# A change to a kernel

A Trainium2 kernel in Tile. Each change is traced through the code before it is run; then its result is given, and at the end why.

## The inputs

From the reference program:

~~~python
D_MODEL = 2048
BATCH = 1
SEQ = 256
DEPTH = 1
DIFF_HEADS = 8
DIFF_QK_DIM = 64
DIFF_V_DIM = 2 * DIFF_QK_DIM
DIFF_DIM = DIFF_HEADS * DIFF_V_DIM
Q_BLOCK = 128
RWKV_HEADS = 16
RWKV_HEAD_DIM = 64
RWKV_DIM = RWKV_HEADS * RWKV_HEAD_DIM
DECAY_LORA = 64
AAA_LORA = 64
GATE_LORA = 160
RWKV_IN = 3 * RWKV_DIM + 2 * DECAY_LORA + 2 * AAA_LORA + GATE_LORA
N_MEM = 256
MEM_HEADS = 4
MEM_HEAD_DIM = 256
MEM_DIM = MEM_HEADS * MEM_HEAD_DIM
N_BRANCH = 3
BRANCH_DIM = 1024
D_FF = 5632
CONV_WIDTH = 3
N_IN = 3 * DIFF_DIM + RWKV_IN + MEM_DIM + N_BRANCH * D_MODEL
NORM_EPS = 1e-6
LNX_EPS = 64e-5
kernel_name = "hybrid_diffattn_rwkv7_memxattn_convglu_encoder"
_first_inputs = setup_inputs
_narrow_inputs = setup_inputs
~~~

The reference program's inputs, by name, type and shape:

~~~text
x: float32 [1, 256, 2048]
mem: float32 [1, 256, 2048]
attn_norm_g: float32 [1, 2048]
w_in: float32 [1, 2048, 13728]
diff_qk_g: float32 [1, 2, 2, 64]
diff_lambda: float32 [1, 4, 64]
diff_subln_g: float32 [1, 128]
rwkv_mu: float32 [1, 2, 3488]
rwkv_w0: float32 [1, 2, 1024]
rwkv_w2: float32 [1, 2, 64, 1024]
rwkv_a0: float32 [1, 2, 1024]
rwkv_a2: float32 [1, 2, 64, 1024]
rwkv_g2: float32 [1, 160, 1024]
rwkv_k_k: float32 [1, 1024]
rwkv_k_a: float32 [1, 1024]
rwkv_r_k: float32 [1, 16, 64]
rwkv_lnx_g: float32 [1, 1024]
rwkv_lnx_b: float32 [1, 1024]
mem_norm_g: float32 [1, 2048]
w_mem_kv: float32 [1, 2048, 2048]
mem_qk_g: float32 [1, 2, 256]
w_branch: float32 [1, 3, 1024, 2048]
w_out: float32 [1, 2048, 2048]
ffn_norm_g: float32 [1, 2048]
w_ffn_up: float32 [1, 2048, 11264]
ffn_conv_w: float32 [1, 3, 5632]
ffn_conv_b: float32 [1, 5632]
w_ffn_down: float32 [1, 5632, 2048]
~~~

## The kernel

This version passes the check below. Parts that the changes do not touch are left out, as marked.

~~~python
import math
import numpy as np
import concourse.bass as bass
import concourse.tile as tile
from concourse import mybir
F32 = mybir.dt.float32
F32R = mybir.dt.float32r
AF = mybir.ActivationFunctionType
ALU = mybir.AluOpType
AX = mybir.AxisListType
P = 128
S = 256
D = 2048
KT = 16
DFF = 5632
NF = DFF // P
LAM_INIT = 0.8 - 0.6 * math.exp(-0.3 * 0)
KAPPA = math.exp(-0.5)
EPS = 1e-6
LNX_EPS = 64e-5
CH = 64
NCH = S // CH
VEC = {}
# ... lines 24 to 30 left out
    _n += _w
NVEC = _n
CST = {}
_n = 0
for _name, _w in (("ident", 128), ("bones", 128), ("ones", 128), ("maskf", 128), ("maskb", 128), ("pmask", 2)):
    CST[_name] = (_n, _n + _w)
    _n += _w
NCST = _n
class Kernel:
    def __init__(self, tc, ctx, A, out, dbg=None):
        self.tc, self.nc, self.ctx, self.A, self.out, self.dbg = tc, tc.nc, ctx, A, out, dbg
        self.side = [[], []]
        self.credit, self.rate = 0.0, 1.7
        self.credit0, self.rate0 = 0.0, 1.6
        self.rate1 = 1.4
        self.n = self.nyield = 0
    def nm(self, s):
        self.n += 1
        return f"{s}_{self.n}"
    def spawn(self, gen, queue=0):
        self.side[queue].append(gen)
    def step(self, queue):
        if self.side[queue]:
            self.nyield += queue
            try:
                next(self.side[queue][0])
            except StopIteration:
                self.side[queue].pop(0)
    def pump(self, k=1):
        self.credit0 += self.rate0 * self.PSTEP / 8
        while self.credit0 >= 1:
            self.credit0 -= 1
            self.step(0)
        self.credit += self.rate * self.PSTEP / 8
        while self.credit >= 1:
            self.credit -= 1
            self.step(1)
    def drain(self):
        while self.side[0] or self.side[1]:
            self.step(0)
            self.step(1)
    def wsplit(self, src, ncol=2048, step=1024):
        nc = self.nc
        parts = []
        for h in range(0, ncol, 1024):
            w = min(1024, ncol - h)
            hi = self.pw.tile([P, 1024], F32R, tag="wh", bufs=self.NWH, name=self.nm("wh"))
            lo = self.pw.tile([P, 1024], F32R, tag="wl", bufs=self.NWL, name=self.nm("wl"))
            raw = self.pw.tile([P, 1024], F32, tag="wr", bufs=self.NWR, name=self.nm("wr"))
            self.wdma = nc.sync.dma_start(out=raw[:, :w], in_=src[:, h:h + w])
            for a in range(0, w, step):
                b = min(w, a + step)
                nc.scalar.activation(hi[:, a:b], raw[:, a:b], AF.Copy)
                nc.vector.tensor_tensor(lo[:, a:b], raw[:, a:b], hi[:, a:b].bitcast(F32), ALU.subtract)
            parts.append((hi, lo, w))
        return parts
    def mmps(self):
        return self.pp.tile([P, 512], F32, tag="mm", bufs=self.NMM, name=self.nm("mm"))
    def sdps(self):
        return self.pp.tile([P, 512], F32, tag="sd", bufs=self.NSD, name=self.nm("sd"))
    def mm(self, out, lhsT, rhs, start, stop, pin=False):
        ins = self.nc.tensor.matmul(out, lhsT, rhs, start=start, stop=stop, skip_group_check=True)
        if self.ORDER or pin:
            self.tc.keep_in_program_order(ins)
    def transpose(self, out, in_, pin=False):
        ins = self.nc.tensor.transpose(out, in_, self.c("ident"))
        if self.ORDER or pin:
            self.tc.keep_in_program_order(ins)
    def fm_part(self, ps, hi, lo, act, kt0, n, first, last):
        for i in range(n):
            a = act(kt0 + i)
            self.mm(ps, hi[:, i, :], a, first and i == 0, False)
            self.mm(ps[:, 0:256], lo[:, i, :], a[:, 0:256], False, last and i == n - 1)
            if i % self.PSTEP == self.PSTEP - 1:
                self.pump()
    def fm_block(self, srcs, act, pumps=1):
        ps = self.mmps()
        kt = 0
        total = sum(n for _, n in srcs) // P
        for src, ncol in srcs:
            for hi, lo, w in self.wsplit(src, ncol):
                n = w // P
                self.fm_part(ps, hi[:, :w].rearrange("p (k m) -> p k m", m=P), lo[:, :w].rearrange("p (k m) -> p k m", m=P),
                             act, kt, n, kt == 0, kt + n == total)
                kt += n
        return ps
    def fm_sum(self, ps, out):
        nc = self.nc
        t = self.pe.tile([P, 256], F32, tag="ev", bufs=self.NEV, name=self.nm("ev"))
        nc.scalar.activation(t, ps[:, 256:512], AF.Copy)
        nc.vector.tensor_tensor(out, ps[:, 0:256], t, ALU.add)
    def ev(self):
        return self.pe.tile([P, 256], F32, tag="ev", bufs=self.NEV, name=self.nm("ev"))
    def tm_group(self, srcs, act, before=None):
        pss = [self.mmps(), self.mmps()]
        kt = 0
# ... lines 127 to 145 left out
    def rsqrt(self, out, v, scale, eps, shape):
        nc = self.nc
        m = self.ev() if shape[1] == 256 else self.ps1.tile(shape, F32, tag=f"rs{shape[1]}", bufs=4, name=self.nm("rsm"))
        nc.vector.tensor_scalar(m, v, scale, eps, ALU.mult, ALU.add)
        r = self.ev() if shape[1] == 256 else self.ps1.tile(shape, F32, tag=f"rs{shape[1]}", bufs=4, name=self.nm("rsr"))
        nc.scalar.activation(r, m, AF.Sqrt)
        nc.vector.reciprocal(r, r)
        t = self.ev() if shape[1] == 256 else self.ps1.tile(shape, F32, tag=f"rs{shape[1]}", bufs=4, name=self.nm("rst"))
        nc.vector.tensor_tensor(t, r, r, ALU.mult)
        nc.vector.tensor_tensor(t, t, m, ALU.mult)
        nc.vector.tensor_scalar(t, t, -0.5, 1.5, ALU.mult, ALU.add)
        nc.vector.tensor_tensor(out, r, t, ALU.mult)
    def v(self, name, i=0, n=1):
        a, _ = VEC[name]
        return self.vec[:, a + i:a + i + n]
    def c(self, name):
        a, b = CST[name]
        return self.cst[:, a:b]
    def build(self):
        nc, tc, A, ctx = self.nc, self.tc, self.A, self.ctx
        self.NWR, self.NWH, self.NWL, self.NMM, self.NSD, self.NEV = 3, 3, 3, 3, 3, 4
        pool = lambda name, side="left", **k: tc.tile_pool(name=name, bufs=1, side=side, reuse_waits="tile", **k)
        self.pp = ctx.enter_context(tc.tile_pool(name="pp", bufs=1, space=bass.MemoryType.PSUM))
        self.pd = ctx.enter_context(tc.tile_pool(name="pd", bufs=1, space=bass.MemoryType.DRAM))
        p0 = ctx.enter_context(pool("p0"))
        self.pw = self.pe = p0
        self.ps1 = p0
        self.vec = p0.tile([P, NVEC], F32, name="vec")
        self.cst = p0.tile([P, NCST], F32, name="cst")
        self.o_dram = {}
        for name in ("mem", "diff", "rwkv"):
            self.o_dram[name] = self.pd.tile([P, 8, S], F32, name=f"o_{name}")
        self.xhl = p0.tile([P, KT, 512], F32R, tag="xhl", name="xhl")
        xact = lambda kt: self.xhl[:, kt, :]
        self.lwT = p0.tile([P, S], F32, name="lwT")
        self.laT = p0.tile([P, S], F32, name="laT")
        self.lgT = p0.tile([P, 2, S], F32, name="lgT")
        self.c0 = p0.tile([P, 28], F32, name="c0")
# ... lines 184 to 188 left out
        memhl = [self.rw.tile([P, 2, 512], F32R, tag="u4", bufs=self.NU4, name=self.nm("memhl")) for _ in range(8)]
        mact = lambda kt: memhl[kt // 2][:, kt % 2, :]
        mraw = [self.a4(f"mraw{q}").rearrange("p (k t) -> p k t", t=256) for q in range(4)]
        xraw = [self.rw.tile([P, 8, 256], F32, tag="u8", bufs=2, name=self.nm("xraw")) for _ in range(2)]
        nc.scalar.dma_start(out=self.vec, in_=A["vecs"])
        def x_load():
            for k in range(0, KT, 4):
                with self.tc.issue_after(self.wdma.ins):
                    nc.sync.dma_start(out=xraw[k // 8][:, k % 8:k % 8 + 4, :], in_=A["xT"][:, k:k + 4, :])
                for _ in range(2):
                    yield
        def mem_load(kt):
            if kt < 4 and kt % 2 == 0:
                nc.sync.dma_start(out=mraw[0][:, kt:kt + 2, :], in_=A["memT"][:, kt:kt + 2, :])
            elif kt % 4 == 0:
                nc.sync.dma_start(out=mraw[kt // 4], in_=A["memT"][:, kt:kt + 4, :])
            if kt == 4:
                nc.sync.dma_start(out=self.cst, in_=A["csts"])
        def mem_split(kt):
            mem_load(kt)
            src, dst = mraw[kt // 4][:, kt % 4, :], mact(kt)
            nc.scalar.activation(dst[:, 0:256], src, AF.Identity, scale=self.v("mem_g", kt))
            nc.vector.scalar_tensor_tensor(dst[:, 256:512], src, self.v("mem_g", kt), dst[:, 0:256].bitcast(F32), ALU.mult, ALU.subtract)
# ... lines 212 to 224 left out
        self.mrstd = p0.tile([P, 2], F32, name="mrstd")
        macc = self.rw.tile([P, 512], F32, tag="t2", bufs=8, name="macc")[:, 0:256]
        xacc = self.rw.tile([P, 512], F32, tag="t2", bufs=8, name="xacc")[:, 0:256]
        def mstat():
            yield from sumsq(macc, mraw)
            for _ in range(5):
                yield
            ssm = self.sdps()
            for th in range(2):
                self.mm(ssm[:, th * 2:th * 2 + 2], macc[:, th * P:(th + 1) * P], self.c("ones")[:, 0:2], True, True, th == 0)
            self.rsqrt(self.mrstd, ssm[:, 0:4:2], 1.0 / D, EPS, [P, 2])
        def xnorm():
# ... lines 237 to 241 left out
            rstd = p0.tile([P, S], F32, tag="rstdb", name="xrstd")
            self.rsqrt(rstd, ssx[:, 0:256], 1.0 / D, EPS, [P, S])
            yield
            for kt in range(KT):
                t = self.ev()
                nc.vector.scalar_tensor_tensor(t, xraw[kt // 8][:, kt % 8, :], self.v("attn_g", kt), rstd, ALU.mult, ALU.mult)
                nc.scalar.activation(self.xhl[:, kt, 0:256], t, AF.Copy)
                nc.vector.tensor_tensor(self.xhl[:, kt, 256:512], t, self.xhl[:, kt, 0:256].bitcast(F32), ALU.subtract)
                yield
        self.ready = mstat()
# ... lines 252 to 254 left out
        self.mem_kv(mact, 1)
        nc.vector.tensor_tensor(self.c0, self.v("mu0", 0, 28), self.v("mu1", 0, 28), ALU.add)
        nc.vector.tensor_scalar(self.c0, self.c0, -1.0, 1.0, ALU.mult, ALU.add)
        while self.xn in self.side[0]:
            self.step(0)
        self.rate0 = 1.2
        self.lora(xact)
        self.setup_rwkv()
        self.rwkv_cols(xact, 0)
        self.mem_q(xact, 0)
        self.mem_q(xact, 1)
        self.diff_group(xact, 0)
        self.rwkv_cols(xact, 1)
        self.diff_group(xact, 1)
        self.rate0 = self.rate1
        self.rwkv_cols(xact, 2)
        print("left0", len(self.side[0]))
        while self.side[0]:
            self.step(0)
        atctx.close()
        px = ctx.enter_context(pool("px"))
        acc = px.tile([P, KT, S], F32, name="acc")
        brctx = ExitStack()
        pb = brctx.enter_context(pool("pb"))
        def load_o(name):
            ohl = []
            for k in range(0, 8, 2):
                raw = pb.tile([P, 2, S], F32, tag="oraw", bufs=2, name=self.nm("oraw"))
                nc.scalar.dma_start(out=raw, in_=self.o_dram[name][:, k:k + 2, :])
                o = pb.tile([P, 2, 512], F32R, tag="ohl", bufs=4, name=self.nm("ohl"))
                nc.scalar.activation(o[:, :, 0:256], raw, AF.Copy)
                nc.vector.tensor_tensor(o[:, :, 256:512], raw, o[:, :, 0:256].bitcast(F32), ALU.subtract)
                ohl.append(o)
            return ohl
        def branch(name, n):
            ohl = None
            for bp in range(8):
                sig = []
                for j in range(2):
                    ps = self.fm_block([(A["w_gate"][n, 2 * bp + j], 2048)], xact)
                    s = self.ev()
                    self.fm_sum(ps, s)
                    nc.scalar.activation(s, s, AF.Sigmoid)
                    sig.append(s)
                if ohl is None:
                    ohl = load_o(name)
                parts = self.wsplit(A["w_br"][n, bp])
                for j in range(2):
                    hi, lo, w = parts[j]
                    ps = self.mmps()
                    self.fm_part(ps, hi.rearrange("p (k m) -> p k m", m=P), lo.rearrange("p (k m) -> p k m", m=P),
                                 lambda kt: ohl[kt // 2][:, kt % 2, :], 0, 8, True, True)
                    b = 2 * bp + j
                    t = self.ev()
                    self.fm_sum(ps, t)
                    if name == "mem":
                        nc.gpsimd.tensor_tensor(acc[:, b, :], t, sig[j], ALU.mult)
                        continue
                    nc.vector.tensor_tensor(t, t, sig[j], ALU.mult)
                    if name == "diff":
                        nc.gpsimd.tensor_tensor(acc[:, b, :], acc[:, b, :], t, ALU.add)
                    else:
                        nc.vector.tensor_tensor(t, acc[:, b, :], t, ALU.add)
                        z = zhl[b // 2][:, b % 2, :]
                        nc.scalar.activation(z[:, 0:256], t, AF.Copy)
                        nc.vector.tensor_tensor(z[:, 256:512], t, z[:, 0:256].bitcast(F32), ALU.subtract)
        branch("mem", 2)
        self.rwkv_cols(xact, 3)
        branch("diff", 0)
        print("left", len(self.side[1]), self.nyield)
        self.drain()
        rwctx.close()
        zctx = ExitStack()
        pz = zctx.enter_context(pool("pz", side="right"))
        zhl = [pz.tile([P, 2, 512], F32R, name=f"zhl{i}") for i in range(8)]
        branch("rwkv", 1)
        x1hl = p0.tile([P, KT, 512], F32R, tag="xhl", name="x1hl")
        zact = lambda kt: zhl[kt // 2][:, kt % 2, :]
        sacc = pz.tile([P, S], F32, name="sacc")
        xr = None
        for b in range(16):
            if b % 2 == 0:
                xr = pb.tile([P, 2, S], F32, tag="oraw", bufs=2, name=self.nm("xr"))
                nc.scalar.dma_start(out=xr, in_=A["xT"][:, b:b + 2, :])
            ps = self.fm_block([(A["w_out"][b], 2048)], zact)
            t = self.ev()
            self.fm_sum(ps, t)
            x1 = acc[:, b, :]
            nc.vector.tensor_tensor(x1, t, xr[:, b % 2, :], ALU.add)
            nc.scalar.activation(x1hl[:, b, 0:256], x1, AF.Identity, scale=self.v("ffn_g", b))
            nc.vector.scalar_tensor_tensor(x1hl[:, b, 256:512], x1, self.v("ffn_g", b), x1hl[:, b, 0:256].bitcast(F32), ALU.mult, ALU.subtract)
            sq = sacc if b == 0 else self.ev()
            nc.scalar.activation(sq, x1, AF.Square)
# ... lines 348 to 351 left out
        rstd = p0.tile([P, S], F32, tag="rstdb", name="frstd")
# ... lines 353 to 356 left out
        ahl = [pa.tile([P, 512], F32R, name=f"ahl{f}") for f in range(NF)]
# ... lines 358 to 383 left out
    ORDER = False
    def sdma(self, out, in_):
        self.nc.gpsimd.dma_start(out=out, in_=in_)
    def a4(self, name):
        return self.at.tile([P, 1024], F32, tag="a4", bufs=6, name=self.nm(name))
    def a2(self, name):
        return self.at.tile([P, 512], F32, tag="a2", bufs=4, name=self.nm(name))
    def mem_kv(self, mact, g):
        nc, A = self.nc, self.A
# ... lines 393 to 405 left out
        while self.ready in self.side[0]:
# ... lines 407 to 410 left out
        self.kv.append((kmT, vm))
    def mem_q(self, xact, g):
        nc, A = self.nc, self.A
        pss = self.tm_group([A["w_mq"][g, q] for q in range(4)], xact)
        qt = self.a2x4("qtok")
        for th in range(2):
            nc.scalar.activation(qt[:, th, :], pss[th], AF.Copy)
        self.spawn(self.mem_attn(g, qt, *self.kv[g]))
    def a2x4(self, name):
        return self.a4(name).rearrange("p (h c) -> p h c", h=2)
    def mem_norm(self, kt, kT, gain, gscale, rstd=None):
        nc = self.nc
        ss = self.ps1.tile([P, 4], F32, tag="ss4", bufs=2, name=self.nm("ss4"))
# ... lines 424 to 429 left out
        rs = self.ps1.tile([P, 4], F32, tag="ss4r", bufs=2, name=self.nm("ss4r"))
# ... lines 431 to 437 left out
        gt = self.ps1.tile([P, 2], F32, tag="gt2", bufs=2, name=self.nm("gt2"))
# ... lines 439 to 448 left out
    def mem_attn(self, g, qt, kT, vm):
# ... lines 450 to 452 left out
        E, PT = {}, {}
        def scores(h):
            ps = self.sdps()
            for qh in range(2):
                for dh in range(2):
                    self.mm(ps[:, qh * 256:(qh + 1) * 256], qT[:, h * 2 + dh, qh * P:(qh + 1) * P], kT[:, h * 2 + dh, :], dh == 0, dh == 1)
            mx = self.ps1.tile([P, 2], F32, tag="mx", bufs=4, name=self.nm("mx"))
            nc.vector.tensor_reduce(mx, ps.rearrange("p (q m) -> p q m", q=2), AX.X, ALU.max, negate=True)
            e = E[h] = self.a2("e").rearrange("p (q m) -> p q m", q=2)
            sm = self.ps1.tile([P, 2], F32, tag="mx", bufs=4, name=self.nm("sm"))
            for qh in range(2):
                nc.scalar.activation(e[:, qh, :], ps[:, qh * 256:(qh + 1) * 256], AF.Exp, bias=mx[:, qh:qh + 1], accum_out=sm[:, qh:qh + 1])
            nc.vector.reciprocal(sm, sm)
            for qh in range(2):
                nc.vector.tensor_scalar(e[:, qh, :], e[:, qh, :], sm[:, qh:qh + 1], None, ALU.mult)
        def turn(h):
            ps = self.sdps()
            for mh in range(2):
                for qh in range(2):
                    self.transpose(ps[:, mh * 256 + qh * P:mh * 256 + (qh + 1) * P], E[h][:, qh, mh * P:(mh + 1) * P])
            PT[h] = self.a2("pT").rearrange("p (q m) -> p q m", q=2)
            nc.scalar.activation(PT[h], ps.rearrange("p (q m) -> p q m", q=2), AF.Copy)
        def values(h):
            ps = self.sdps()
            for vh in range(2):
                for mh in range(2):
                    self.mm(ps[:, vh * 256:(vh + 1) * 256], vm[:, mh, h * 256 + vh * P:h * 256 + (vh + 1) * P], PT[h][:, mh, :], mh == 0, mh == 1)
            o = self.a2("o").rearrange("p (q m) -> p q m", q=2)
            nc.scalar.activation(o, ps.rearrange("p (q m) -> p q m", q=2), AF.Copy)
            hh = g * 2 + h
            self.sdma(out=self.o_dram["mem"][:, hh * 2:hh * 2 + 2, :], in_=o)
        scores(0)
        yield
        scores(1)
        yield
        yield
        turn(0)
        yield
        values(0)
        turn(1)
        yield
        values(1)
        yield
    def diff_group(self, xact, g):
        nc, A = self.nc, self.A
        if g == 0:
            self.dist = self.at.tile([P, 2, 256], F32, name="dist")
            with self.tc.issue_after(self.wdma.ins):
                nc.sync.dma_start(out=self.dist, in_=A["dist"])
            lamb = self.at.tile([P, 256], F32, name="lamb")
            with self.tc.issue_after(self.wdma.ins):
                nc.sync.dma_start(out=lamb, in_=A["lam"].partition_broadcast(P))
            pr = self.at.tile([P, 128], F32, name="lampr")
            lv = lamb.rearrange("p (a b c) -> p a b c", a=2, b=2)
            nc.vector.tensor_tensor(pr.rearrange("p (a c) -> p a c", a=2), lv[:, :, 0, :], lv[:, :, 1, :], ALU.mult)
            l2 = self.at.tile([P, 2], F32, name="lam2")
            nc.vector.tensor_reduce(l2, pr.rearrange("p (a c) -> p a c", a=2), AX.X, ALU.add)
            nc.scalar.activation(l2, l2, AF.Exp)
            self.lam = self.at.tile([P, 1], F32, name="lam")
            nc.vector.tensor_tensor(self.lam, l2[:, 0:1], l2[:, 1:2], ALU.subtract)
            nc.vector.tensor_scalar(self.lam, self.lam, LAM_INIT, None, ALU.add)
            self.dqg = self.at.tile([P, 1], F32, name="dqg")
            nc.vector.tensor_scalar(self.dqg, self.v("dq"), 0.125, None, ALU.mult)
            self.dsg = self.at.tile([P, 1], F32, name="dsg")
            nc.vector.tensor_scalar(self.dsg, self.v("subln"), 1.0 - LAM_INIT, None, ALU.mult)
        tok = []
        trs = []
        for i in range(3):
            pss = self.tm_group([A["w_diff"][g, i, q] for q in range(4)], xact)
            t = self.a2x4("dtok")
            for th in range(2):
                nc.scalar.activation(t[:, th, :], pss[th], AF.Copy)
            tok.append(t)
            if i < 2:
                tT = self.a4("dT").rearrange("p (h t) -> p h t", t=256)
                trs.append(tT)
                self.spawn(self.diff_norm(t, tT, self.dqg if i == 0 else self.v("dk")))
        self.spawn(self.diff_attn(g, trs[0], trs[1], tok[2]))
    def diff_norm(self, t, tT, gain):
        nc = self.nc
        ss = self.ps1.tile([P, 16], F32, tag="ss16", bufs=2, name=self.nm("ss16"))
        for th in range(2):
            sq = self.a2("sq")
            nc.scalar.activation(sq, t[:, th, :], AF.Square)
            nc.vector.tensor_reduce(ss[:, th * 8:(th + 1) * 8], sq.rearrange("p (h c) -> p h c", c=64), AX.X, ALU.add)
        yield
        rs = self.ps1.tile([P, 16], F32, tag="ss16", bufs=2, name=self.nm("rs16"))
# ... lines 540 to 552 left out
    def diff_attn(self, g, qT, kT, vt):
        nc = self.nc
        E, PT = {}, {}
        O = self.a4("do")
        ov = O.rearrange("p (u v) -> p u v", v=P)
        def scores(h):
            slope = 2.0 ** (-8.0 * (g * 4 + h + 1) / 8.0)
            es, rcs, pss = [], [], []
            for m in range(2):
                ps = self.sdps()
                for qh in range(2):
                    self.mm(ps[:, qh * 256:(qh + 1) * 256], qT[m * 64:(m + 1) * 64, h, qh * P:(qh + 1) * P], kT[m * 64:(m + 1) * 64, h, :], True, True)
                pss.append(ps)
            for m in range(2):
                e = self.a2("e").rearrange("p (q m) -> p q m", q=2)
                nc.vector.scalar_tensor_tensor(e, self.dist, -slope, pss[m].rearrange("p (q m) -> p q m", q=2), ALU.mult, ALU.add)
                mx = self.ps1.tile([P, 2], F32, tag="mx", bufs=4, name=self.nm("mx"))
                nc.vector.tensor_reduce(mx, e, AX.X, ALU.max, negate=True)
                sm = self.ps1.tile([P, 2], F32, tag="sm", bufs=4, name=self.nm("sm"))
                for qh in range(2):
                    nc.scalar.activation(e[:, qh, :], e[:, qh, :], AF.Exp, bias=mx[:, qh:qh + 1], accum_out=sm[:, qh:qh + 1])
                es.append(e)
                rcs.append(sm)
            for m in range(2):
                nc.vector.reciprocal(rcs[m], rcs[m])
                if m == 1:
                    nc.vector.tensor_scalar(rcs[m], rcs[m], self.lam, None, ALU.mult)
            for qh in range(2):
                nc.vector.tensor_scalar(es[1][:, qh, :], es[1][:, qh, :], rcs[1][:, qh:qh + 1], None, ALU.mult)
                nc.vector.scalar_tensor_tensor(es[0][:, qh, :], es[0][:, qh, :], rcs[0][:, qh:qh + 1], es[1][:, qh, :], ALU.mult, ALU.subtract)
            E[h] = es[0]
        def turn(h):
            ps = self.sdps()
            for kh in range(2):
                for qh in range(2):
                    self.transpose(ps[:, kh * 256 + qh * P:kh * 256 + (qh + 1) * P], E[h][:, qh, kh * P:(kh + 1) * P])
            PT[h] = self.a2("pT").rearrange("p (q m) -> p q m", q=2)
            nc.scalar.activation(PT[h], ps.rearrange("p (q m) -> p q m", q=2), AF.Copy)
        def values(h):
            ps = self.sdps()
            for qh in range(2):
                for kh in range(2):
                    self.mm(ps[:, qh * P:(qh + 1) * P], PT[h][:, kh, qh * P:(qh + 1) * P], vt[:, kh, h * P:(h + 1) * P], kh == 0, kh == 1)
            nc.scalar.activation(O[:, h * 256:(h + 1) * 256], ps[:, 0:256], AF.Copy)
        scores(0)
        yield
        scores(1)
        yield
        turn(0)
        yield
        scores(2)
        yield
        values(0)
        turn(1)
        yield
        scores(3)
        yield
        values(1)
        turn(2)
        yield
        values(2)
        yield
        turn(3)
        yield
        values(3)
        ss = self.ps1.tile([P, 8], F32, tag="oss", bufs=2, name=self.nm("oss"))
        for i in range(2):
            sq = self.a2("osq")
            nc.scalar.activation(sq, O[:, i * 512:(i + 1) * 512], AF.Square)
            nc.vector.tensor_reduce(ss[:, i * 4:(i + 1) * 4], sq.rearrange("p (u v) -> p u v", v=P), AX.X, ALU.add)
        yield
        rs = self.ps1.tile([P, 8], F32, tag="oss", bufs=2, name=self.nm("ors"))
        self.rsqrt(rs, ss, 1.0 / 128, EPS, [P, 8])
        nc.vector.tensor_tensor(ov, ov, rs.unsqueeze(2).broadcast_to([P, 8, P]), ALU.mult)
        yield
        yield
# ... lines 629 to 637 left out
    def shift(self, ps, idx, out):
        nc = self.nc
        p = self.ev()
        self.fm_sum(ps, p)
        nc.scalar.activation(out, p, AF.Identity, scale=self.c0[:, idx:idx + 1])
        nc.vector.scalar_tensor_tensor(out[:, 1:256], p[:, 0:255], self.v("mu0", idx), out[:, 1:256], ALU.mult, ALU.add)
        nc.vector.scalar_tensor_tensor(out[:, 0:255], p[:, 1:256], self.v("mu1", idx), out[:, 0:255], ALU.mult, ALU.add)
    def lora(self, xact):
        nc, A = self.nc, self.A
        outs = [self.lwT, self.laT, self.lgT[:, 0, :], self.lgT[:, 1, :]]
        for i in range(4):
            ps = self.fm_block([(A["w_lora"][i], 2048)], xact)
            self.shift(ps, 24 + i, outs[i])
            if i == 0:
                nc.scalar.activation(outs[0], outs[0], AF.Tanh)
            if i >= 2:
                nc.scalar.activation(outs[i], outs[i], AF.Sigmoid)
    def setup_rwkv(self):
        nc = self.nc
        self.scanm = self.rw.tile([P, 512], F32, name="scanm")
        nc.gpsimd.memset(self.scanm, 1.0)
        nc.gpsimd.memset(self.scanm.rearrange("p (a t) -> p a t", t=CH)[:, :, 0:1], 0.0)
    def u4(self, name):
        return self.rw.tile([P, 1024], F32, tag="u4", bufs=self.NU4, name=self.nm(name))
    def t2(self, name):
        return self.rw.tile([P, 512], F32, tag="t2", bufs=8, name=self.nm(name))
    def s1(self, name):
        return self.rw.tile([P, 256], F32, tag="s1", bufs=7, name=self.nm(name))
    def rwkv_cols(self, xact, qd):
        nc, A = self.nc, self.A
        r, k, v = [self.rw.tile([P, 2, S], F32, tag="r2", bufs=3, name=self.nm("rkv")) for _ in range(3)]
        for i, dst in ((1, k), (0, r), (2, v)):
            for b in range(2):
                ps = self.fm_block([(A["w_rkv"][qd, i * 2 + b], 2048)], xact)
                self.shift(ps, i * 8 + qd * 2 + b, dst[:, b, :])
        self.spawn(self.rwkv(qd, r, k, v), 1)
    def rwkv(self, qd, r, k, v):
        nc, A = self.nc, self.A
        DV, GP, AC, PE = nc.vector, nc.gpsimd, nc.scalar, nc.tensor
        blk = lambda b: qd * 2 + b
        flat = lambda t: t.rearrange("p b t -> p (b t)")
        ch = lambda t: t.rearrange("p b (c t) -> p (b c) t", t=CH)
        n2 = lambda t: t.rearrange("p (b t) -> p b t", b=2)
        kk, sq = n2(self.t2("kk")), n2(self.t2("sq"))
        for b in range(2):
            DV.tensor_scalar(kk[:, b, :], k[:, b, :], self.v("k_k", blk(b)), None, ALU.mult)
        AC.activation(sq, kk, AF.Square)
        ps = self.sdps()
        for b in range(2):
            self.mm(ps[:, b * 256:(b + 1) * 256], self.c("bones"), sq[:, b, :], True, True)
        AC.activation(flat(sq), ps, AF.Sqrt)
        DV.tensor_scalar(flat(sq), flat(sq), 1e-12, None, ALU.max)
        yield
        DV.reciprocal(flat(sq), flat(sq))
        yield
        GP.tensor_tensor(flat(kk), flat(kk), flat(sq), ALU.mult)
        DV.tensor_tensor(flat(sq), flat(r), flat(k), ALU.mult)
        rkb = self.s1("rkb").rearrange("p (b m) -> p b m", b=2)
        for b in range(2):
            DV.tensor_scalar(rkb[:, b, :], self.c("bones"), self.v("r_k", blk(b)), None, ALU.mult)
        ps = self.sdps()
        for b in range(2):
            self.mm(ps[:, b * 256:(b + 1) * 256], rkb[:, b, :], sq[:, b, :], True, True)
        bonus = self.rw.tile([P, 512], F32, tag="bonus", bufs=1, name=self.nm("bonus"))
        DV.tensor_tensor(bonus, ps, flat(v), ALU.mult)
        yield
        wa = self.t2("wa").rearrange("p (a c) -> p a c", a=2)
        self.sdma(out=wa, in_=A["wa2"][:, qd])
        QR, BK, PC = [], [], []
        for d in range(2):
            dr = slice(d * 64, (d + 1) * 64)
            ps = self.sdps()
            for b in range(2):
                self.mm(ps[:, b * 256:(b + 1) * 256], wa[dr, 0, b * P:(b + 1) * P], self.lwT[dr, :], True, True)
            sg = n2(self.t2("sg"))
            for b in range(2):
                AC.activation(sg[:, b, :], ps[:, b * 256:(b + 1) * 256], AF.Sigmoid, bias=self.v("w0", d * 8 + blk(b)))
            ps = self.sdps()
            for b in range(2):
                self.mm(ps[:, b * 256:(b + 1) * 256], wa[dr, 1, b * P:(b + 1) * P], self.laT[dr, :], True, True)
            a = n2(self.t2("a"))
            for b in range(2):
                AC.activation(a[:, b, :], ps[:, b * 256:(b + 1) * 256], AF.Sigmoid, bias=self.v("a0", d * 8 + blk(b)))
            yield
            cum = n2(self.t2("cum"))
            if d == 0:
                DV.tensor_tensor_scan(flat(cum), self.scanm, flat(sg), 0.0, ALU.mult, ALU.add)
            else:
                DV.tensor_tensor_scan(flat(cum)[:, ::-1], self.scanm, flat(sg)[:, ::-1], 0.0, ALU.mult, ALU.add)
            Pt, Pi = n2(self.t2("Pt")), sg
            AC.activation(Pt, cum, AF.Exp, scale=-KAPPA)
            AC.activation(Pi, cum, AF.Exp, scale=KAPPA)
            yield
            end = CH - 1 if d == 0 else 0
            pc = self.ps1.tile([P, 2, NCH, 2], F32, tag="pc", bufs=4, name=self.nm("pc"))
            pend = Pt.rearrange("p b (c t) -> p b c t", t=CH)[:, :, :, end:end + 1]
            for b in range(2):
                DV.tensor_tensor(pc[:, b], pend[:, b].broadcast_to([P, NCH, 2]), self.c("pmask").unsqueeze(1).broadcast_to([P, NCH, 2]), ALU.mult)
            PC.append(pc)
            qr = self.u4("qr").rearrange("p (u x t) -> p u x t", u=8, x=2)
            bk = self.u4("bk").rearrange("p (u x t) -> p u x t", u=8, x=2)
            if d == 0:
                GP.tensor_tensor(qr[:, :, 0, 1:], ch(kk)[:, :, 1:], ch(Pt)[:, :, :-1], ALU.mult)
                DV.tensor_copy(qr[:, :, 0, 0:1], ch(kk)[:, :, 0:1])
            else:
                GP.tensor_tensor(qr[:, :, 0, :-1], ch(kk)[:, :, :-1], ch(Pt)[:, :, 1:], ALU.mult)
                DV.tensor_copy(qr[:, :, 0, CH - 1:], ch(kk)[:, :, CH - 1:])
# ... lines 745 to 748 left out
            for b in range(2):
                DV.tensor_scalar(a[:, b, :], a[:, b, :], -1.0, self.v("k_a", blk(b)), ALU.add, ALU.mult)
            DV.scalar_tensor_tensor(flat(a), flat(a), 1.0, flat(k), ALU.add, ALU.mult)
            DV.tensor_tensor(bk[:, :, 1, :], ch(a), ch(Pi), ALU.mult)
            QR.append(qr)
            BK.append(bk)
            yield
        BKT, W = [], []
        for d in range(2):
            t = self.u4("bkt").rearrange("p (u m) -> p u m", u=8)
            for b in range(2):
                ps = self.sdps()
                for c in range(NCH):
                    self.transpose(ps[:, c * P:(c + 1) * P], BK[d][:, b * NCH + c].rearrange("p x t -> p (x t)"))
                AC.activation(t[:, b * NCH:(b + 1) * NCH, :], ps.rearrange("p (u m) -> p u m", m=P), AF.Copy)
                yield
            BKT.append(t)
        G = []
        for d in range(2):
            gt = self.rw.tile([P, 16, P], F32, tag="u8", bufs=2, name=self.nm("G"))
            mask = self.c("maskf" if d == 0 else "maskb").unsqueeze(1).broadcast_to([P, 4, P])
            for i in range(4):
                ps = self.sdps()
# ... lines 772 to 776 left out
                yield
            G.append(gt)
        W = [self.u4("w").rearrange("p (u m) -> p u m", u=8) for _ in range(2)]
        for b in range(2):
            ps = self.sdps()
            for c in range(NCH):
                if b == 0 and c == 0:
                    self.mm(ps[64:128, 0:P], v[:, 0, 0:CH], self.c("ident"), True, True)
                else:
                    at = b * S + (c - 1) * CH
                    self.transpose(ps[:, c * P:(c + 1) * P], flat(v)[:, at:at + P])
            for d in range(2):
                AC.activation(W[d][64:128, b * NCH:(b + 1) * NCH, :], ps[64:128].rearrange("p (u m) -> p u m", m=P), AF.Copy)
            yield
        jt = self.u4("jt").rearrange("p (u i) -> p u i", i=32)
        for s in range(2):
            rr = slice(s * 32, (s + 1) * 32)
            DV.tensor_copy(jt[rr, 0:16, :], G[0][rr, :, rr])
            DV.transpose(jt[rr, 16:32, :], G[1][rr, :, rr])
        mat = self.u4("mat")
        DV.transpose(mat[0:64].rearrange("p (i u) -> p i u", u=32), jt[0:64].rearrange("p u i -> p i u"))
        sol = jt.rearrange("p u i -> p (u i)")
        E = self.solve_engine()
        E.memset(sol[0:64], 0.0)
        E.memset(sol[0:64, ::33], 1.0)
        yield
        m2 = mat[0:64].rearrange("p (c r) -> p c r", r=32)
        s2 = sol[0:64].rearrange("p (c r) -> p c r", r=32)
        tmp = self.s1("tmp")
        for j in range(31, 0, -1):
            n = 32 - j
            t = tmp[0:64, 0:n * j].rearrange("p (c r) -> p c r", r=j)
            E.tensor_tensor(t, m2[:, j:j + 1, 0:j].broadcast_to([64, n, j]), s2[:, j:32, j:j + 1].broadcast_to([64, n, j]), ALU.mult)
            E.tensor_tensor(s2[:, j:32, 0:j], s2[:, j:32, 0:j], t, ALU.subtract)
            if j % self.SOLVE_STEP == 0:
                yield
        ss = self.u4("ss").rearrange("p (u i) -> p u i", i=32)
        DV.transpose(ss[0:64].rearrange("p u i -> p i u"), s2)
        nt = self.t2("nt").rearrange("p (u i) -> p u i", i=32)
        TI = [self.u4("ti").rearrange("p (u i) -> p u i", i=64) for _ in range(2)]
        R = [slice(0, 32), slice(32, 64)]
        DV.transpose(nt[R[0]], ss[R[0], 0:16, :])
        for s in range(2):
            AC.activation(TI[0][R[s], :, R[s]], ss[R[s], 0:16, :], AF.Copy)
            DV.transpose(TI[1][R[s], :, R[s]], ss[R[s], 16:32, :])
            GP.memset(TI[s][R[1 - s], :, R[s]], 0.0)
        for _ in range(self.LAG2):
            yield
        y1 = self.t2("y1").rearrange("p (u i) -> p u i", i=32)
        for d in range(2):
            ps = self.sdps()
            un = nt[R[0]] if d == 0 else ss[R[1], 16:32, :]
            for u in range(16):
                self.mm(ps[R[1 - d], u * 32:(u + 1) * 32], G[d][R[d], u, R[1 - d]], un[:, u, :], True, True)
            AC.activation(y1[R[1 - d]], ps[R[1 - d]].rearrange("p (u i) -> p u i", i=32), AF.Copy)
        yield
        for d in range(2):
            ps = self.sdps()
            for u in range(16):
                self.mm(ps[R[d], u * 32:(u + 1) * 32], y1[R[1 - d], u, :], TI[d][R[1 - d], u, R[1 - d]], True, True)
            AC.activation(TI[d][R[d], :, R[1 - d]], ps[R[d]].rearrange("p (u i) -> p u i", i=32), AF.Copy, scale=-1.0)
        yield
        Z = [None, None]
        Yt = [self.rw.tile([P, 2, 256], F32, tag="yt", bufs=2, name=self.nm("yt")) for _ in range(2)]
        for step in range(NCH):
            for stage in self.chunk_steps(step, QR, G, BKT, W, TI, PC, Z, Yt):
                yield
        for _ in range(self.LAG):
            yield
        y = Yt[0].rearrange("p h c -> p (h c)")
        DV.tensor_tensor(y, y, Yt[1].rearrange("p h c -> p (h c)"), ALU.add)
        yg = y.rearrange("p (g c) -> p g c", c=64)
        mn = self.ps1.tile([P, 8], F32, tag="mn", bufs=4, name=self.nm("mn"))
        DV.tensor_reduce(mn, yg, AX.X, ALU.add)
        DV.tensor_scalar(mn, mn, 1.0 / 64, None, ALU.mult)
        DV.tensor_tensor(yg, yg, mn.unsqueeze(2).broadcast_to([P, 8, 64]), ALU.subtract)
        sq = self.t2("ysq")
        AC.activation(sq, y, AF.Square)
        yield
        vr = self.ps1.tile([P, 8], F32, tag="mn", bufs=4, name=self.nm("vr"))
        DV.tensor_reduce(vr, sq.rearrange("p (g c) -> p g c", c=64), AX.X, ALU.add)
        rs = self.ps1.tile([P, 8], F32, tag="mn", bufs=4, name=self.nm("rs"))
        self.rsqrt(rs, vr, 1.0 / 64, LNX_EPS, [P, 8])
        DV.tensor_tensor(yg, yg, rs.unsqueeze(2).broadcast_to([P, 8, 64]), ALU.mult)
        for _ in range(self.LAG2):
            yield
        g2 = self.t2("g2").rearrange("p (a c) -> p a c", a=2)
        self.sdma(out=g2[:, 0, :], in_=A["g2"][0:128, qd * 256:(qd + 1) * 256])
        self.sdma(out=g2[0:32, 1, :], in_=A["g2"][128:160, qd * 256:(qd + 1) * 256])
        ps = self.sdps()
        for b in range(2):
            for th in range(2):
                self.transpose(ps[:, b * 256 + th * P:b * 256 + (th + 1) * P], Yt[0][:, th, b * P:(b + 1) * P])
        o = n2(self.t2("o"))
        for b in range(2):
            AC.activation(o[:, b, :], ps[:, b * 256:(b + 1) * 256], AF.Identity, scale=self.v("lnx_g", blk(b)), bias=self.v("lnx_b", blk(b)))
        DV.tensor_tensor(flat(o), flat(o), bonus, ALU.add)
        ps = self.sdps()
        for b in range(2):
            self.mm(ps[:, b * 256:(b + 1) * 256], g2[:, 0, b * P:(b + 1) * P], self.lgT[:, 0, :], True, False)
            self.mm(ps[:, b * 256:(b + 1) * 256], g2[0:32, 1, b * P:(b + 1) * P], self.lgT[0:32, 1, :], False, True)
        DV.tensor_tensor(flat(o), flat(o), ps, ALU.mult)
        self.sdma(out=self.o_dram["rwkv"][:, qd * 2:qd * 2 + 2, :], in_=o)
        yield
    SOLVE_STEP = 1
    PSTEP = 4
    LAG, LAG2 = 4, 3
    def solve_engine(self):
        return self.nc.vector
    def chunk_steps(self, step, QR, G, BKT, W, TI, PC, Z, Yt):
        nc = self.nc
        DV, AC = nc.vector, nc.scalar
        first, last = step == 0, step == NCH - 1
        cs = [step, NCH - 1 - step]
        xy = [self.pp.tile([P, 256], F32, tag="xy", bufs=2, name=self.nm("xy")) for _ in range(2)]
        X = [self.s1("X") for _ in range(2)]
        unit = lambda h, d: h * NCH + cs[d]
        hc = lambda h: slice(h * 64, (h + 1) * 64)
        wv = lambda d, h, rows: W[d][rows, (h // 2) * NCH + cs[d], (h % 2) * 64:(h % 2) * 64 + 64]
        wrow = lambda d, rows: W[d].rearrange("p (b c) m -> p b c m", b=2)[rows, :, cs[d], :]
        x2 = lambda t, rows: t[rows].rearrange("p (b m) -> p b m", b=2)
        for d in range(2):
            if not first:
                for b in range(2):
                    self.mm(xy[d][:, b * P:(b + 1) * P], QR[d][:, b * NCH + cs[d]].rearrange("p x t -> p (x t)"), Z[d][:, b * P:(b + 1) * P], b == 0, False)
            for h in range(4):
                self.mm(xy[d][0:64, hc(h)], G[d][64:128, unit(h, d), 0:64], wv(d, h, slice(64, 128)), first and h == 0, False)
        for d in range(2):
            AC.activation(X[d][0:64], xy[d][0:64], AF.Copy)
        yield
        for d in range(2):
            for h in range(4):
                self.mm(xy[d][0:64, hc(h)], TI[d][0:64, unit(h, d), :], X[d][0:64, hc(h)], h == 0, True)
            AC.activation(wrow(d, slice(0, 64)), x2(xy[d], slice(0, 64)), AF.Copy, scale=-1.0)
        yield
        for d in range(2):
            if not last:
                zp = self.sdps()
                for b in range(2):
                    u = b * NCH + cs[d]
                    self.mm(zp[:, b * P:(b + 1) * P], BKT[d][:, u, :], W[d][:, u, :], b == 0, True)
                zn = self.s1("Z")
                if first:
                    src = zp[:, 0:256]
                else:
                    DV.tensor_tensor(zn, zp[:, 0:256], Z[d], ALU.add)
                    src = zn
                DV.tensor_tensor(zn.rearrange("p (b e v) -> p b e v", b=2, e=2), src.rearrange("p (b e v) -> p b e v", b=2, e=2),
                                 PC[d][:, :, cs[d], :].unsqueeze(3).broadcast_to([P, 2, 2, 64]), ALU.mult)
                Z[d] = zn
            for h in range(4):
                self.mm(xy[d][64:128, hc(h)], G[d][:, unit(h, d), 64:128], wv(d, h, slice(0, 128)), first and h == 0, True)
            ysb = self.s1("Y")
            AC.activation(ysb[64:128], xy[d][64:128], AF.Copy)
            c = cs[d]
            self.sdma(out=Yt[d][(c % 2) * 64:(c % 2) * 64 + 64, c // 2, :], in_=ysb[64:128])
        yield
def host_arrays(inp):
# ... lines 935 to 940 left out
    A = {}
# ... lines 942 to 963 left out
    def put(name, x):
        a, b = VEC[name]
        vec[:, a:b] = x
# ... lines 967 to 989 left out
    def putc(name, x):
        a, b = CST[name]
        cst[:, a:b] = x
# ... lines 993 to 1006 left out
def make(nc, arrays, dbg=None):
    from contextlib import ExitStack
    aps = {n: nc.dram_tensor("in_" + n, a.shape, F32, kind="ExternalInput").ap() for n, a in arrays.items()}
    out = nc.dram_tensor("out_0", (D, S), F32, kind="ExternalOutput").ap()
    with tile.TileContext(nc, schedule_with_timeline_sim=False) as tc:
        with ExitStack() as ctx:
            Kernel(tc, ctx, aps, out, dbg).build()
def kernel(**inputs):
    import concourse.bacc as bacc
    from concourse.bass_utils import run_bass_kernel_spmd as _run
    arrays = host_arrays(inputs)
    nc = bacc.Bacc("TRN2", target_bir_lowering=False, num_devices=1)
    make(nc, arrays)
    r = _run(nc, [{"in_" + n: a for n, a in arrays.items()}], core_ids=[0])
    return np.ascontiguousarray(np.asarray(r.results[0]["out_0"]).T).reshape(1, S, D)
~~~

## The check

Each version is built for the chip and then run in the instruction-level simulator with its race detector on. The run must end, and the outputs must be finite and agree with the reference within bounds. A version can fail by a data race, a semaphore race, a deadlock, NaN or inf, wrong values, a read of memory that it has not written, or a refusal by the build. The simulator fills memory that was never written with NaN and refuses most reads of bytes that still belong to an earlier tile. Tile gives a tile its slot at its first write; tiles of one tag take their slots in the order in which the code first writes them, while other ready work may be reordered; a deadlock over slots is found when the kernel is built.

## Change 1, to the kernel above

~~~diff
--- before.py
+++ after.py
@@ -40,7 +40,7 @@
     def __init__(self, tc, ctx, A, out, dbg=None):
         self.tc, self.nc, self.ctx, self.A, self.out, self.dbg = tc, tc.nc, ctx, A, out, dbg
         self.side = [[], []]
-        self.credit, self.rate = 0.0, 1.7
+        self.credit, self.rate = 0.0, 1.75
         self.credit0, self.rate0 = 0.0, 1.6
         self.rate1 = 1.4
         self.n = self.nyield = 0
@@ -288,16 +288,21 @@
             return ohl
         def branch(name, n):
             ohl = None
+            sigs = []
+            ahead = 1 if name == "rwkv" else 0
             for bp in range(8):
-                sig = []
-                for j in range(2):
-                    ps = self.fm_block([(A["w_gate"][n, 2 * bp + j], 2048)], xact)
-                    s = self.ev()
-                    self.fm_sum(ps, s)
-                    nc.scalar.activation(s, s, AF.Sigmoid)
-                    sig.append(s)
-                if ohl is None:
-                    ohl = load_o(name)
+                while len(sigs) < min(8, bp + 1 + ahead):
+                    sig = []
+                    for j in range(2):
+                        ps = self.fm_block([(A["w_gate"][n, 2 * len(sigs) + j], 2048)], xact)
+                        s = pz.tile([P, 256], F32, tag="sig", bufs=6, name=self.nm("sig")) if ahead else self.ev()
+                        self.fm_sum(ps, s)
+                        nc.scalar.activation(s, s, AF.Sigmoid)
+                        sig.append(s)
+                    sigs.append(sig)
+                    if ohl is None:
+                        ohl = load_o(name)
+                sig = sigs[bp]
                 parts = self.wsplit(A["w_br"][n, bp])
                 for j in range(2):
                     hi, lo, w = parts[j]
@@ -484,13 +489,15 @@
         scores(0)
         yield
         scores(1)
-        yield
-        yield
+        for _ in range(1 + self.AT1):
+            yield
         turn(0)
-        yield
+        for _ in range(self.AT2):
+            yield
         values(0)
         turn(1)
-        yield
+        for _ in range(self.AT2):
+            yield
         values(1)
         yield
     def diff_group(self, xact, g):
@@ -597,16 +604,19 @@
         scores(0)
         yield
         scores(1)
-        yield
+        for _ in range(self.AT1):
+            yield
         turn(0)
         yield
         scores(2)
-        yield
+        for _ in range(self.AT3):
+            yield
         values(0)
         turn(1)
         yield
         scores(3)
-        yield
+        for _ in range(self.AT3):
+            yield
         values(1)
         turn(2)
         yield
@@ -688,13 +698,13 @@
         AC.activation(flat(sq), ps, AF.Sqrt)
         DV.tensor_scalar(flat(sq), flat(sq), 1e-12, None, ALU.max)
         yield
-        DV.reciprocal(flat(sq), flat(sq))
-        yield
-        GP.tensor_tensor(flat(kk), flat(kk), flat(sq), ALU.mult)
+        GP.tensor_tensor(flat(kk), flat(kk), flat(sq), ALU.divide)
         DV.tensor_tensor(flat(sq), flat(r), flat(k), ALU.mult)
         rkb = self.s1("rkb").rearrange("p (b m) -> p b m", b=2)
         for b in range(2):
             DV.tensor_scalar(rkb[:, b, :], self.c("bones"), self.v("r_k", blk(b)), None, ALU.mult)
+        for _ in range(self.LAGB):
+            yield
         ps = self.sdps()
         for b in range(2):
             self.mm(ps[:, b * 256:(b + 1) * 256], rkb[:, b, :], sq[:, b, :], True, True)
@@ -791,27 +801,31 @@
         jt = self.u4("jt").rearrange("p (u i) -> p u i", i=32)
         for s in range(2):
             rr = slice(s * 32, (s + 1) * 32)
-            DV.tensor_copy(jt[rr, 0:16, :], G[0][rr, :, rr])
+            AC.activation(jt[rr, 0:16, :], G[0][rr, :, rr], AF.Copy)
             DV.transpose(jt[rr, 16:32, :], G[1][rr, :, rr])
+        yield
         mat = self.u4("mat")
         DV.transpose(mat[0:64].rearrange("p (i u) -> p i u", u=32), jt[0:64].rearrange("p u i -> p i u"))
-        sol = jt.rearrange("p u i -> p (u i)")
-        E = self.solve_engine()
-        E.memset(sol[0:64], 0.0)
-        E.memset(sol[0:64, ::33], 1.0)
-        yield
-        m2 = mat[0:64].rearrange("p (c r) -> p c r", r=32)
-        s2 = sol[0:64].rearrange("p (c r) -> p c r", r=32)
+        AC.activation(mat[64:128], mat[0:64], AF.Copy)
+        sol = self.t2("sol")
+        GP.memset(sol, 0.0)
+        GP.memset(sol[0:64, ::34], 1.0)
+        GP.memset(sol[64:128, 1::34], 1.0)
+        yield
+        m2 = mat.rearrange("p (c r) -> p c r", r=32)
+        s2 = sol.rearrange("p (c r) -> p c r", r=32)
         tmp = self.s1("tmp")
         for j in range(31, 0, -1):
-            n = 32 - j
-            t = tmp[0:64, 0:n * j].rearrange("p (c r) -> p c r", r=j)
-            E.tensor_tensor(t, m2[:, j:j + 1, 0:j].broadcast_to([64, n, j]), s2[:, j:32, j:j + 1].broadcast_to([64, n, j]), ALU.mult)
-            E.tensor_tensor(s2[:, j:32, 0:j], s2[:, j:32, 0:j], t, ALU.subtract)
+            c0 = j // 2
+            n = 16 - c0
+            t = tmp[:, 0:n * j].rearrange("p (c r) -> p c r", r=j)
+            DV.tensor_tensor(t, m2[:, j:j + 1, 0:j].broadcast_to([P, n, j]), s2[:, c0:16, j:j + 1].broadcast_to([P, n, j]), ALU.mult)
+            DV.tensor_tensor(s2[:, c0:16, 0:j], s2[:, c0:16, 0:j], t, ALU.subtract)
             if j % self.SOLVE_STEP == 0:
                 yield
         ss = self.u4("ss").rearrange("p (u i) -> p u i", i=32)
-        DV.transpose(ss[0:64].rearrange("p u i -> p i u"), s2)
+        for s in range(2):
+            DV.transpose(ss[0:64, :, s::2].rearrange("p u i -> p i u"), s2[s * 64:(s + 1) * 64])
         nt = self.t2("nt").rearrange("p (u i) -> p u i", i=32)
         TI = [self.u4("ti").rearrange("p (u i) -> p u i", i=64) for _ in range(2)]
         R = [slice(0, 32), slice(32, 64)]
@@ -858,7 +872,7 @@
         rs = self.ps1.tile([P, 8], F32, tag="mn", bufs=4, name=self.nm("rs"))
         self.rsqrt(rs, vr, 1.0 / 64, LNX_EPS, [P, 8])
         DV.tensor_tensor(yg, yg, rs.unsqueeze(2).broadcast_to([P, 8, 64]), ALU.mult)
-        for _ in range(self.LAG2):
+        for _ in range(self.LAG3):
             yield
         g2 = self.t2("g2").rearrange("p (a c) -> p a c", a=2)
         self.sdma(out=g2[:, 0, :], in_=A["g2"][0:128, qd * 256:(qd + 1) * 256])
@@ -880,9 +894,8 @@
         yield
     SOLVE_STEP = 1
     PSTEP = 4
-    LAG, LAG2 = 4, 3
-    def solve_engine(self):
-        return self.nc.vector
+    LAG, LAG2, LAG3, LAGB = 4, 3, 4, 0
+    AT1, AT2, AT3 = 1, 1, 1
     def chunk_steps(self, step, QR, G, BKT, W, TI, PC, Z, Yt):
         nc = self.nc
         DV, AC = nc.vector, nc.scalar
~~~

### Trace

1. Hunks in order.
- `self.rate` goes from 1.7 to 1.75, the pacing of queue 1.
- `branch`: list `sigs`, `ahead` = 1 for "rwkv"; new tag `sig` in `pz`, [P,256] F32, bufs=6.
- `mem_attn` and `diff_attn`: yields become loops over `AT1`, `AT2`, `AT3`, all 1.
- `rwkv` head: reciprocal and GP multiply become a GP `ALU.divide`; one yield goes; a `LAGB` = 0 loop appears.
- Solve: jt copy moves to ScalarE; `mat[64:128]` is filled; `sol` moves from jt to its own t2 tile [P,512]; loop runs 128 partitions with `c0 = j // 2`; two transposes into `ss`.
- Tail: `LAG2` becomes `LAG3` = 4; `solve_engine` is removed.

2. Pacing: can a slower rwkv generator hold r, k, v past the next `rwkv_cols`? Tag r2 has 3 slots, all taken by one quad, so the next quad's writes wait for the old generator's reads. The last read of v is in the W transposes, `self.transpose(..., flat(v)[:, at:at + P])`. Yields before the last such read, old, over the printed lines: 1 + 1 + 1 (bonus) + 6 (d loop) + 4 (BKT) + 8 (G) + 1 = 22. New, over the printed lines: 21, because the reciprocal's yield is gone and `LAGB` adds none. The rate is higher too, so these reads come no later in step count and sooner in pump count. After the W stage the new yield past jt and one extra in `LAG3` touch only generator-owned tiles. Queue 1 steps only `self.side[1][0]`, so two quads never interleave, and `self.drain()` empties it before `rwctx.close()` and before `branch("rwkv", 1)` reads `o_dram`.

3. `branch`, ahead = 0: bp=0 needs len < 1, so one pair is made, then `load_o`; bp=7 needs len < 8, one pair. This is the old order with two `ev` tiles, and the conditional expression does not evaluate `pz`.
ahead = 1: bp=0 makes pairs 0 and 1, with `ohl` loaded after pair 0. bp=1 makes pair 2; bp=2 makes pair 3, whose slots are those of pair 0, last read in bp=0's `nc.vector.tensor_tensor(t, t, sig[j], ALU.mult)`. bp=6 makes pair 7; bp=7 makes none since min(8,9)=8. No index reaches 16. Two pairs live in six slots cannot block. Is `pz` bound at that call? `pz = zctx.enter_context(...)` comes before `branch("rwkv", 1)`, and closures read it late, as `zhl` is read.

4. Space: `sig` adds 6 KiB to a `pz` that has 32 KiB of zhl and 1 KiB of sacc, opened after `rwctx.close()`. Visible tiles beside it: about 36 KiB weights, 4 ev, 32 xhl, 16 acc, 20 pb, a few KiB of constants; near 150 KiB, against the roughly 208 KiB usable that the Trainium skill's SBUF page gives. Whether `pz` is closed before `pa` opens lies in left-out lines and is not guessed.

5. Attention yields: `range(1 + self.AT1)` gives 2, the others 1. The counts are equal to the old ones. The class attributes `AT1, AT2, AT3 = 1, 1, 1` define the names.

6. `GP.tensor_tensor(flat(kk), flat(kk), flat(sq), ALU.divide)`: both inputs and the output are SBUF, so the GpSimd ban on PSUM is respected. `sq` was bounded by `ALU.max` with 1e-12, so no zero divisor. The next line, `DV.tensor_tensor(flat(sq), flat(r), ...)`, overwrites sq after the GP read, a WAR dependency that Tile orders. Is divide available there? The Trainium skill does not say for GpSimd; no printed line contradicts it, so this remains a residual risk. The value kk/sq equals the old kk·(1/sq) up to rounding.

7. jt: ScalarE writes rows 0:32 and 32:64, columns 0:16; VectorE writes columns 16:32. All of jt[0:64] is written before the transpose to `mat[0:64]` reads it. Then `AC.activation(mat[64:128], mat[0:64], AF.Copy)` covers the upper half, so `m2` over 128 partitions has no unwritten byte. Input starts at partition 0 and output at 64, each in 64 consecutive partitions; the start partition is per operand, and the skill's Vector page treats input and output start quadrants as separate, though for ScalarE it states no such rule. Both starts are quadrant aligned.

8. `sol`: 16 rows of 32. Low partitions hold row 2q, whose diagonal is at 32q + 2q = 34q: `::34` gives 0, 34, ..., 510, sixteen points. High partitions hold row 2q+1, diagonal 34q + 1: `1::34` gives 1, ..., 511, sixteen points. The zero memset is on the same engine and each partition belongs to the same Q7 core in both instructions; the overlapping writes are tracked by Tile as well.

9. Loop. j=31: c0=15, n=1, t holds 31 elements; rows 30 (low) and 31 (high). Row 30 must be unchanged: its s2[...,31] is 0, so the product is 0. j=16: c0=8, n=8, 128 elements; rows 16 and 17 upward. j=17: n=8, 136 elements; rows 16 and up, with row 16's column 17 zero. j=15: n=9, 135. j=1: c0=0, n=16, 16 elements; row 0 has zero in column 1. The largest size fits tmp's 256. Does a skipped row exist? Low needs q ≥ ceil(j/2), high q ≥ floor(j/2); c0 = floor(j/2) covers both. Extra rows are multiplied by an exact zero with finite m2. Shapes [P,n,j] agree on both sides, and the two inputs start at partition 0. The t2 slot: between sol's first write and its last read only nt may follow, and the earlier t2 tiles are read earlier, so eight slots suffice.

10. Writeback: old block c put s2[.., c, r] at ss[r, u, c]. New: `ss[0:64, :, s::2]` permuted to [64,16,32] with input `s2[s*64:(s+1)*64]` of [64,16,32]; block q lands at i = s + 2q, exactly row 2q+s. With s=0 and 1 all 32 columns are written before `nt` reads `ss[R[0], 0:16, :]`. Quadrants 2 and 3 go to 0 and 1 in the s=1 transpose, so the 32x32 blocks keep the half order. Both dims are multiples of 32 in partition and free block, and a strided output was already the form used.

11. jt is now released after the mat transpose instead of after the solve, so tag u4 has less live at once. `E` and `solve_engine` have no remaining printed use; `LAG2` is still defined.

12. Weighing: no fault was found. The riskiest new access is the 128-partition read of `mat`, closed by `AC.activation(mat[64:128], mat[0:64], AF.Copy)`; the row split is closed by `c0 = j // 2` with exact zeros. Remaining doubt lies in the GpSimd divide and the shifted-quadrant transpose at build. The forecast is that the version passes.

Verdict before the run: it passes the check (chance of passing: 80 in 100).

### Result

The version was refused by the build.

~~~text
AssertionError: tensor_tensor on nc.gpsimd: divide with in0 dt.float32, in1 dt.float32 and out dt.float32 has no Pool-engine datapath: with a floating-point out the Pool engine runs only pow, or add, subtract and mult on floating-point inputs (neuron-cc: NCC_IBIR766 "the Pool engine only supports pow/add/subtract/mult for float TensorTensor", or NCC_IXCG966 / NCC_IXCG083 when in0 is a 32- or 64-bit integer); use nc.vector.tensor_tensor
  line 143, in tm_group: self.pump()
  line 67, in pump: self.step(1)
  line 56, in step: next(self.side[queue][0])
  line 701, in rwkv: GP.tensor_tensor(flat(kk), flat(kk), flat(sq), ALU.divide)
~~~

## Trying a fix

The message refuses `tensor_tensor` on `nc.gpsimd` with `divide` when in0, in1 and out are float32: with a floating-point output the Pool engine has only pow, add, subtract and mult. The last frame, line 701 in `rwkv`, is `GP.tensor_tensor(flat(kk), flat(kk), flat(sq), ALU.divide)`, reached through `pump` and `self.step(1)` as the first `rwkv` generator on queue 1 resumes after its first yield. The change set it off by folding `DV.reciprocal` and the Pool multiply into one Pool divide. Trace step 6 only left this as a doubt. A repair needs the quotient from an engine that can divide. The message names `nc.vector.tensor_tensor`; moving the line to `DV` keeps the single instruction and the dropped yield, which restoring the reciprocal would not. The other printed Pool `tensor_tensor` calls use mult or add.

~~~diff
--- before.py
+++ after.py
@@ -699,5 +699,5 @@
         DV.tensor_scalar(flat(sq), flat(sq), 1e-12, None, ALU.max)
         yield
-        GP.tensor_tensor(flat(kk), flat(kk), flat(sq), ALU.divide)
+        DV.tensor_tensor(flat(kk), flat(kk), flat(sq), ALU.divide)
         DV.tensor_tensor(flat(sq), flat(r), flat(k), ALU.mult)
         rkb = self.s1("rkb").rearrange("p (b m) -> p b m", b=2)
~~~

The divide now runs on the engine the message names, with all operands in SBUF from partition 0 and `sq` at least 1e-12. No tile, slot or yield is added, and the write to `sq` follows on the same engine. A second fault may still be hidden, as the build stopped before the solve: the `GP.memset` of `sol[64:128, 1::34]` starts at partition 64 after one from partition 0, and the `s = 1` transpose moves quadrants. Passing remains likely. Chance of passing: 80 in 100.

The patched version was refused by the build.

~~~text
DOES NOT COMPILE: (TensorTensor: I-1558)Source Kernel "kernel:"File "kernel.py",line 701 [INTERNAL_ERROR] [NCC_IXCG966] Instruction engine check failed (DVE)
 6# 0x0000564A0787059B in bin/walrus_driver
[cut]
~~~

### A second try, on top of the first

The first try named the refused line rightly, but its patch fell short: the Pool message is gone, and the compiler now refuses the moved instruction. The new message names a TensorTensor, I-1558, at line 701, with `NCC_IXCG966` and "Instruction engine check failed (DVE)"; its stack is cut. Line 701 is `DV.tensor_tensor(flat(kk), flat(kk), flat(sq), ALU.divide)`, the only printed divide. The first message refused that operation on Pool, and this one refuses it on the Vector engine, so a two-tensor divide has to go altogether. A repair can supply the quotient from instructions the passing kernel already used in this place: `DV.reciprocal` on `sq`, then the Pool multiply into `kk`. Only the divide is undone; the removed yield, the `LAGB` loop and the 128-partition solve stay.

~~~diff
--- before.py
+++ after.py
@@ -699,5 +699,6 @@
         DV.tensor_scalar(flat(sq), flat(sq), 1e-12, None, ALU.max)
         yield
-        DV.tensor_tensor(flat(kk), flat(kk), flat(sq), ALU.divide)
+        DV.reciprocal(flat(sq), flat(sq))
+        GP.tensor_tensor(flat(kk), flat(kk), flat(sq), ALU.mult)
         DV.tensor_tensor(flat(sq), flat(r), flat(k), ALU.mult)
         rkb = self.s1("rkb").rearrange("p (b m) -> p b m", b=2)
~~~

Both instructions stood in the passing version with these operands, so neither should be refused. Without a yield between them, the Pool multiply still depends on the reciprocal, and the next write of `sq` on the multiply's read; Tile orders both. No tile or slot is added. The simulator has not yet judged the solve or its Pool memsets starting at partitions 0 and 64, so some risk stays, but the recount of rows and slots favours passing. Chance of passing: 84 in 100.

The patched version passed the check.

The last run confirms that the patched version builds and passes; it was not run on a chip. The patch cures the fault for the check and gives up only the merging of reciprocal and multiply. The first try said that restoring the reciprocal would not keep "the dropped yield"; the last patch restores it with no yield. The first try also counted on an engine "that can divide"; the compiler refused that divide on the Vector engine.

## Why change 1 failed

The rule for Pool comes from the first message: for a floating-point output its tensor_tensor has no divide. The second run adds that the compiler also refuses the float32 divide of two tensors on the Vector engine, although the first message points to that engine. Before the change `DV.reciprocal(flat(sq), flat(sq))` made the quotient a product, so GpSimd only multiplied and neither rule applied.

On a chip. The build refuses this version, so no program exists and nothing reaches a chip.

The trace in hindsight. Step 6 went wrong. It quoted the failing line, asked "Is divide available there?", and left it as "a residual risk" because "no printed line contradicts it". Step 12 then forecast a pass. Operand memory and a zero divisor were tested; the operation's legality on the engine was not settled. The printed code gave a hint: the passing kernel took its reciprocal on VectorE, and every GpSimd tensor_tensor printed in that kernel used only mult or add. The hint does not prove the rule; knowledge of the operations each engine accepts was required.

Step 8 gave a false reason. The cores are counted from the operand's start, so for partitions 64 to 79 the memset of `sol` uses core 4 and that of `sol[64:128, 1::34]` uses core 0. They are not the same core. What remains there is a dependency on the overlapping bytes, which Tile tracks; the patched version keeps these lines and passed the check.

The yield counts 22 and 21, taken over the printed lines, the diagonal points and the solve bounds recount correctly.

To carry over. When a change moves an arithmetic operation to `nc.gpsimd.tensor_tensor` or gives it a new ALU operation there, check that operation against the Pool list in the message: for a float output, pow, or add, subtract and mult on float inputs. Check the engine it is moved to as well: a float32 tensor_tensor divide was refused on the Vector engine too.
